# A change to a kernel

A Trainium2 kernel in raw Bass. Each change is traced through the code before it is run; then its result is given, and at the end why.

## The inputs

From the reference program:

~~~python
D_MODEL = 1024
BATCH = 1
SEQ = 128
DEPTH = 1
DEC_BATCH = 1
DEC_SEQ = 1024
PAST_LEN = 128
GRID_W = 64
CHUNK = 128
EPS = 1e-6
SSD_HEADS = 8
SSD_HEADDIM = 64
SSD_WIDTH = SSD_HEADS * SSD_HEADDIM
SSD_GROUPS = 2
SSD_STATE = 128
SSD_CONV = 5
XBC_DIM = SSD_WIDTH + 2 * SSD_GROUPS * SSD_STATE
RET_HEADS = 8
RET_KDIM = 64
RET_VDIM = 64
RET_QK_WIDTH = RET_HEADS * RET_KDIM
RET_V_WIDTH = RET_HEADS * RET_VDIM
ROPE_BASE = 10000.0
MIX_WIDTH = SSD_WIDTH + RET_V_WIDTH
PROJ_WIDTH = SSD_WIDTH + XBC_DIM + 2 * SSD_HEADS + 2 * RET_QK_WIDTH + 2 * RET_V_WIDTH
PEER_HEADS = 8
PEER_NKEYS = 128
PEER_EXPERTS = PEER_NKEYS * PEER_NKEYS
PEER_QDIM = 256
PEER_HALF = PEER_QDIM // 2
PEER_TOPK = 16
PEER_BLOCK = 128
kernel_name = 'hybrid_ssd_retention_peer_diffusion_step'
~~~

The reference program's inputs, by name, type and shape:

~~~text
x_prompt: float32 [1, 128, 1024]
x_sample: float32 [1, 1024, 1024]
state_ssd_fwd: float32 [1, 1, 8, 64, 128]
state_ssd_bwd: float32 [1, 1, 8, 64, 128]
state_ret_fwd: float32 [1, 1, 8, 64, 64]
state_ret_bwd: float32 [1, 1, 8, 64, 64]
c: float32 [1, 1024]
c_ctx: float32 [1024]
w_mod: float32 [1, 1024, 6144]
b_mod: float32 [1, 6144]
ln1_w: float32 [1, 1024]
w_in: float32 [1, 1024, 3600]
conv_w: float32 [1, 5, 1024]
conv_b: float32 [1, 1024]
dt_bias_f: float32 [1, 8]
dt_bias_b: float32 [1, 8]
a_log_f: float32 [1, 8]
a_log_b: float32 [1, 8]
d_skip: float32 [1, 8]
ssm_norm_w: float32 [1, 512]
ret_logit_f: float32 [1, 8]
ret_logit_b: float32 [1, 8]
ret_gn_w: float32 [1, 512]
ret_gn_b: float32 [1, 512]
w_out: float32 [1, 1024, 1024]
ln2_w: float32 [1, 1024]
peer_wq: float32 [1, 1024, 2048]
peer_keys: float32 [1, 8, 2, 128, 128]
peer_u: float32 [1, 16384, 1024]
peer_v: float32 [1, 16384, 1024]
lnf_w: float32 [1024]
~~~

## The kernel

This version passes the check below. Parts that the changes do not touch are left out, as marked.

~~~python
from contextlib import ExitStack
import numpy as np
import concourse.bass as bass
from concourse import mybir
F32 = mybir.dt.float32
F32R = mybir.dt.float32r
U32 = mybir.dt.uint32
ALU = mybir.AluOpType
ACT = mybir.ActivationFunctionType
AXX = mybir.AxisListType.X
UPTO = 99
P = 128
# ... lines 13 to 16 left out
GT = 3
DENSE = NT - GT
TE = DENSE * P
HEADS = 8
HD = 64
# ... lines 22 to 28 left out
NKEY = 128
TOPK = 16
NSEL = HEADS * TOPK
# ... lines 32 to 133 left out
def norm_transpose(nc, g, v):
    with ExitStack() as ctx:
# ... lines 136 to 155 left out
        def tiles(eng, body):
            body(0, 0, 0)
            with eng.Fori(0, (NT - 1) // 2) as i:
# ... lines 159 to 161 left out
        def _(act):
# ... lines 163 to 166 left out
            def body(t, s, seq):
                act.wait_ge(turned, t + 1)
                for k in range(H):
                    a = act.activation(g.hT[:, k, bass.ds(t * P, P)], g.ps[4 * s + k // 4][:, (k % 4) * P:(k % 4 + 1) * P],
# ... lines 171 to 174 left out
        def _(dve):
# ... lines 176 to 190 left out
            def evac(t, s, seq):
                dve.wait_ge(turned, t + 1)
                for k in range(H, KD):
                    a = dve.tensor_scalar(g.hT[:, k, bass.ds(t * P, P)], g.ps[4 * s + k // 4][:, (k % 4) * P:(k % 4 + 1) * P],
# ... lines 195 to 199 left out
            with dve.Fori(0, (NT - 1) // 2 - 1) as i:
# ... lines 201 to 226 left out
def project_in(nc, g):
# ... lines 228 to 233 left out
    with ExitStack() as ctx:
# ... lines 235 to 268 left out
        def groups(eng, body):
            body(0, 0)
            with eng.Fori(0, 2) as i:
# ... lines 272 to 274 left out
        def _(pool):
# ... lines 276 to 285 left out
            with pool.Fori(0, NB // 2 - 1) as i:
# ... lines 287 to 294 left out
        def _(sp):
# ... lines 296 to 303 left out
            with sp.Fori(0, NB // 2) as i:
# ... lines 305 to 332 left out
        def _(pe):
            with pe.Fori(0, NB // 2) as i:
# ... lines 335 to 374 left out
        def _(act):
# ... lines 376 to 382 left out
            for q in range(T // TG):
                cols = slice(q * TG, (q + 1) * TG)
                act.activation(h_hi[:, :, cols], g.hT[:, :, cols], ACT.Copy).then_inc(h_hi_ready, 1)
# ... lines 386 to 407 left out
            with act.Fori(0, NB // 2 - 1) as i:
# ... lines 409 to 434 left out
        def _(dve):
# ... lines 436 to 443 left out
            for q in range(T // TG):
                cols = slice(q * TG, (q + 1) * TG)
                dve.wait_ge(h_hi_ready, q + 1)
                dve.tensor_tensor(g.hT_lo[:, :, cols], g.hT[:, :, cols], f(h_hi[:, :, cols]), ALU.subtract).then_inc(h_lo_ready, 1)
# ... lines 448 to 465 left out
            with dve.Fori(0, NB // 2 - 1) as i:
# ... lines 467 to 603 left out
    mm = pe.matmul(bank[:], g.eye[:], g.mask[:, q // 2], start=True, stop=False, skip_group_check=True)
    for h in range(4):
        mm = pe.matmul(bank[:, h * P:(h + 1) * P], g.cum[:, r, 4 * q + h:4 * q + h + 1].broadcast_to([P, P]), g.ident[:],
                       start=False, stop=(h == 3), skip_group_check=True)
# ... lines 608 to 615 left out
def chunk_terms(nc, g):
    QK, V = slice(0, 2 * W_), 2 * W_
    with ExitStack() as ctx:
# ... lines 619 to 713 left out
        def _(dve):
# ... lines 715 to 718 left out
            def turn(n):
# ... lines 720 to 733 left out
            turn(0)
            for n in range(NT):
# ... lines 736 to 741 left out
                if n + 1 < NT:
                    turn(n + 1)
# ... lines 744 to 835 left out
def mix_tokens(nc, g):
    with ExitStack() as ctx:
        sb = lambda n, s, d=F32: ctx.enter_context(nc.sbuf_tensor(n, s, d))
        pair = lambda n, s: [sb(f"{n}{i}", s) for i in range(2)]
        sems = []
        sem = lambda n: new_sem(nc, ctx, f"mx_{n}", sems)
        rec, cfr, qT, c_in = pair("mxrec", [P, 3 * W_]), pair("mxcfr", [HD, W_]), pair("mxqT", [HD, HEADS, P]), pair("mxC", [P, 2, P])
        zg, xt = pair("mxzg", [P, 2 * W_]), pair("mxx", [P, D])
        sf, sr = pair("sf", [P, W_]), pair("sr", [HD, HEADS, 2, HD])
# ... lines 845 to 847 left out
        ycat, yT = pair("ycat", [P, 2 * W_]), sb("yT", [P, KD, P])
# ... lines 849 to 916 left out
        def _(act):
# ... lines 918 to 927 left out
            def normed(n, banks, many):
                act.wait_ge(turned, n + 1)
                for k in range(many):
                    z = act.activation(g.hT[:, k, n * P:(n + 1) * P], g.ps[banks + k // 4][:, (k % 4) * P:(k % 4 + 1) * P],
# ... lines 932 to 961 left out
        def _(dve):
# ... lines 963 to 1052 left out
            for k in range(4, KD):
                z = dve.tensor_scalar(g.hT[:, k, (NT - 1) * P:T], g.ps[1][:, (k % 4) * P:(k % 4 + 1) * P],
# ... lines 1055 to 1057 left out
        def _(pe):
# ... lines 1059 to 1078 left out
            def turn(n, banks):
# ... lines 1080 to 1084 left out
            for n in range(NT):
# ... lines 1086 to 1102 left out
                if n:
                    turn(n - 1, 4)
            turn(NT - 1, 0)
# ... lines 1106 to 1121 left out
def score_lists(nc, g):
    CH = ((0, GT * P), (GT * P, GT * P + TE // 2), (GT * P + TE // 2, T))
    f = lambda ap: ap.bitcast(F32)
    with ExitStack() as ctx:
# ... lines 1126 to 1142 left out
        halves = lambda j: (g.hT[:, j, 0:GT * P], g.hT[:, j, GT * P:T])
# ... lines 1144 to 1168 left out
                act.activation(g.h_hi[:, k, :], many, ACT.Copy).then_inc(h_hi_ready, 1)
            split_w(1)
            for j in range(NL):
                for c, (a, b) in enumerate(CH):
                    act.wait_ge(q_done, 3 * j + c + 1)
                    if c == 0 and j >= 2:
                        act.wait_ge(s_done, 3 * (j - 1))
                    act.activation(qT[j % 2][:, a:b], g.ps[3 * (j % 2) + c][:, 0:b - a], ACT.Copy).then_inc(q_copied, 1)
                if j >= 1:
                    copy_scores(j - 1)
                if j + 2 < NL:
                    split_w(j + 2)
            copy_scores(NL - 1)
            for q in range(GT):
                for i in range(2):
                    act.wait_ge(turned, 2 * q + i + 1)
                    act.activation(g.hrow[:, q, i * 512:(i + 1) * 512], g.ps[2 * q + i][:], ACT.Copy).then_inc(rows_copied, 1)
            for e in range(2):
                act.wait_ge(g.u_loaded[e], 16)
                act.activation(g.u_hi[e][:], g.uw[e][:], ACT.Copy).then_inc(g.u_hi_ready, 1)
        @block.gpsimd
        def _(pool):
            for j in range(NL):
                pool.wait_ge(w_hi_ready, j + 1)
                pool.tensor_tensor(w_lo[j % 2][:], w[j % 2][:], f(w_hi[j % 2][:]), ALU.subtract).then_inc(w_lo_ready, 1)
            for e in range(2):
                pool.wait_ge(g.u_hi_ready, e + 1)
                pool.tensor_tensor(g.u_lo[e][:], g.uw[e][:], f(g.u_hi[e][:]), ALU.subtract).then_inc(g.u_lo_ready, 1)
        @block.vector
        def _(dve):
            own = Chain(dve, chain)
            for k in range(KD):
                few, many = halves(k)
                dve.wait_ge(h_hi_ready, k + 1)
                dve.tensor_tensor(hg_lo[:, k, :], few, f(hg_hi[:, k, :]), ALU.subtract)
                dve.tensor_tensor(g.h_lo[:, k, :], many, f(g.h_hi[:, k, :]), ALU.subtract).then_inc(h_lo_ready, 1)
            for j in range(NL - 1):
                dve.wait_ge(s_copied, 3 * j + 3)
                top_rounds(dve, own.link, pad, lambda t: sc[j % 2][:, t * P:(t + 1) * P], lambda t: g.best[:, t, j, :],
                           lambda t: g.place[:, t, j * TOPK:(j + 1) * TOPK], NT)
                dve.sem_inc(searched, 1)
        @block.tensor
        def _(pe):
            def query(j):
                pe.wait_ge(w_lo_ready, j + 1)
                for c, (a, b) in enumerate(CH):
                    if j >= 2:
                        pe.wait_ge(q_copied, 3 * (j - 2) + c + 1)
                    for k in range(KD):
                        if j == 0 and c == 0:
                            pe.wait_ge(h_lo_ready, k + 1)
                        hi, lo = ((hg_hi[:, k, :], hg_lo[:, k, :]) if c == 0 else
                                  (g.h_hi[:, k, a - GT * P:b - GT * P], g.h_lo[:, k, a - GT * P:b - GT * P]))
                        for i, (x, h) in enumerate(((w_hi, hi), (w_hi, lo), (w_lo, hi))):
                            mm = pe.matmul(g.ps[3 * (j % 2) + c][:, 0:b - a], x[j % 2][:, k, :], h, start=(k == 0 and i == 0),
                                           stop=(k == KD - 1 and i == 2))
                    mm.then_inc(q_done, 1)
            def score(j):
                pe.wait_ge(q_copied, 3 * j + 3)
                for m in range(3):
                    if 3 * j + m >= 2:
                        pe.wait_ge(s_copied, 3 * j + m - 1)
                    for i in range(3):
                        t = 3 * m + i
                        mm = pe.matmul(g.ps[6 + (3 * j + m) % 2][:, i * P:(i + 1) * P], qT[j % 2][:, t * P:(t + 1) * P], keys[:, j, :],
                                       start=True, stop=True)
                    mm.then_inc(s_done, 1)
            query(0)
            pe.wait_ge(keys_in, 16)
            for j in range(1, NL):
                query(j)
                score(j - 1)
            score(NL - 1)
            pe.wait_ge(q_copied, 3 * NL)
            for q in range(GT):
                for i in range(2):
                    for k in range(4):
                        mm = pe.transpose(g.ps[2 * q + i][:, k * P:(k + 1) * P], g.hT[:, 4 * i + k, q * P:(q + 1) * P], g.ident[:])
                    mm.then_inc(turned, 1)
NE = NKEY
# ... lines 1249 to 1257 stand in the diff
HALF = TE // 2
def slots_between(n, a, b, e):
    done = lambda x: n * min(max(x - a, 0), b - a) // (b - a)
    return range(done(e), done(e + 1))
def u_rows_by(e):
    return U1 + (GT * NSEL - U1) * min(max(e + 1 - H1, 0), H2 - H1) // (H2 - H1)
def row_slot(n):
    if n < U1:
        return n % RING1, n // RING1 + 1, n - RING1
# ... lines 1267 to 1275 stand in the diff
        sb = lambda n, s, d=F32: ctx.enter_context(nc.sbuf_tensor(n, s, d))
        sems = []
        sem = lambda n: new_sem(nc, ctx, f"hg_{n}", sems)
        psem = lambda n, k=2: [sem(f"{n}{i}") for i in range(k)]
        pair = lambda n, s, d=F32: [sb(f"{n}{i}", s, d) for i in range(2)]
        uw, u_hi, u_lo = g.uw, g.u_hi, g.u_lo
        so = pair("so", [P, HALF])
        sel3, iota, pad = sb("sel3", [P, 3, TE]), sb("iota", [P, P]), sb("hgpad", [P, 1])
        cand = g.big[:, 4608:6656].rearrange("p (h a b) -> p h a b", h=HEADS, a=TOPK)
        hit = g.big[:, 6656:8704].rearrange("p (s a) -> p s a", a=TOPK)
        placef = g.big[:, 8704:8960].rearrange("p (h s k) -> p h s k", s=2, k=TOPK)
        ab = g.big[:, 8960:9216].bitcast(U32).rearrange("p (s k) -> p s k", s=2)
        abf = g.big[:, 9216:9472].rearrange("p (s k) -> p s k", s=2)
        top = g.big[:, 9472:9600].rearrange("p (h k) -> p h k", h=HEADS)
        pos = g.big[:, 9600:9728].bitcast(U32)
        idx = g.big[:, 9728:9728 + 2 * T].rearrange("p (t s k) -> p t s k", s=2, k=NSEL)
        topv = g.big[:, 9728 + 2 * T:9728 + 3 * T].rearrange("p (t k) -> p t k", t=NT)
# ... lines 1293 to 1299 stand in the diff
        top_ready, exp_done, sel_ready, turned, sel_copied = sem("top"), sem("exp"), sem("sel"), sem("turned"), sem("selc")
        hot_ready, pair_ready, prod, copied, g_stored = sem("hot"), sem("pair"), sem("prod"), sem("copied"), psem("gst")
        picked, row_loaded, dots_done, gelu_done, added = sem("picked"), g.hg_rows, sem("dots"), sem("gelu"), sem("added")
        chain = sem("chain")
        i16 = iota[:, 0:TOPK].unsqueeze(1).broadcast_to([P, NSEL, TOPK])
        spread = lambda s: placef[:, :, s, :].unsqueeze(2).broadcast_to([P, HEADS, TOPK, TOPK])
        ctx.callback(clear_sems, nc, sems)
        block = ctx.enter_context(nc.Block())
        @block.sync
        def _(sp):
            sp.dma_start(iota[:], g.iota_d).then_inc(small, 16)
            sp.sem_inc(so_stored[0], 16)
            sp.sem_inc(so_stored[1], 16)
            def store(e, b):
                sp.wait_ge(act_done, e * 2 + b + 1)
                sp.dma_start(g.s_d[bass.ds(e, 1), :, b * HALF:(b + 1) * HALF].rearrange("o p t -> p (o t)"), so[b][:]).then_inc(so_stored[b], 16)
            def load(e, s):
                sp.wait_ge(u_lo_ready, e - 1)
                sp.dma_start(uw[s][:], g.u_T[bass.ds(e, 1)].rearrange("o p k c -> p (o k) c")).then_inc(u_loaded[s], 16)
            load(2, 0)
            load(3, 1)
            with sp.Fori(0, NE // 2 - 2) as j:
                for s in range(2):
                    for b in range(2):
                        store(j * 2 + s, b)
                    load(j * 2 + (s + 4), s)
            for e in range(NE - 4, NE):
                for b in range(2):
                    store(e, b)
            for b in range(2):
                sp.wait_ge(so_stored[b], 16 * (NE + 1))
        @block.scalar
        def _(act):
            def split_u(e, s, j):
                act.wait_ge(u_loaded[s], j * 16 + 16)
                act.activation(u_hi[s][:], uw[s][:], ACT.Copy).then_inc(u_hi_ready, 1)
            def gelu_half(e, s, b):
                act.wait_ge(s_done, e * 2 + b + 1)
                act.wait_ge(so_stored[b], e * 16 + 16)
                act.activation(so[b][:], g.ps[4 + 2 * s + b][:, 0:HALF], ACT.Gelu_apprx_tanh).then_inc(act_done, 1)
            def gelu(e, s):
                gelu_half(e, s, 0)
                gelu_half(e, s, 1)
# ... lines 1343 to 1349 stand in the diff
            plain(1, 1, 0)
            with act.Fori(1, H1 // 2 - 1) as j:
                plain(j * 2, 0, j)
                plain(j * 2 + 1, 1, j)
            act.wait_ge(top_ready, 1)
            act.activation(topv, topv, ACT.Exp).then_inc(exp_done, 1)
            plain(H1 - 2, 0, H1 // 2 - 1)
            plain(H1 - 1, 1, H1 // 2 - 1)
            for d in range(DENSE):
                act.wait_ge(turned, d + 1)
                act.activation(sel3[:, :, d * P:(d + 1) * P], g.ps[d % 4][:, 0:3 * P].rearrange("p (c t) -> p c t", c=3),
                               ACT.Copy).then_inc(sel_copied, 1)
            def evacuate(d, q):
                r, s, t = d * PER + q, (q // 4) % 2, (q % 4) * G
                if q % 4 == 0:
                    act.wait_ge(g_stored[s], d * 32 + (q // 8) * 16 + 16)
                for b in range(2):
                    act.wait_ge(prod, r * 2 + b + 1)
                    act.activation(out[s].rearrange("p (c t) -> p t c", t=CT)[:, t + b * (G // 2):t + (b + 1) * (G // 2), :],
                                   g.ps[2 * (q % 2) + b][:].rearrange("p (t c) -> p t c", c=P), ACT.Copy).then_inc(copied, 1)
            def put_gates(r, s):
                act.wait_ge(hot_ready, r * 2 + 1)
# ... lines 1372 to 1391 stand in the diff
            act.activation(g.dots, g.dots, ACT.Gelu_apprx_tanh).then_inc(gelu_done, 1)
            plain(H2 + 1, 1, H2 // 2)
            with act.Fori(H2 // 2 + 1, NE // 2 - 1) as j:
                plain(j * 2, 0, j)
                plain(j * 2 + 1, 1, j)
            gelu(NE - 2, 0)
            gelu(NE - 1, 1)
            for s in range(2):
                act.wait_ge(g_stored[s], 16 * (CHUNKS // 2 + 1))
        @block.gpsimd
        def _(pool):
            def gather(n):
                slot, _, last = row_slot(n)
                if n < GT * NSEL and n % NSEL == 0:
                    pool.wait_ge(picked, n // NSEL + 1)
                if n == U1:
                    pool.wait_ge(sel_copied, DENSE)
                if last >= GT * NSEL:
                    pool.wait_ge(added, last - GT * NSEL + 1)
                elif last >= 0:
                    pool.wait_ge(dots_done, last + 1)
                m = n - GT * NSEL
                table, q, i = (g.u_rows, n // NSEL, n % NSEL) if m < 0 else (g.v_rows, m % GT, m // GT)
                pool.indirect_dma_start(rows[slot], None, table, bass.IndirectOffsetOnAxis(ap=g.pick[q][:, i:i + 1], axis=0)).then_inc(row_loaded[slot], 16)
            def low(e):
# ... lines 1417 to 1432 stand in the diff
            link = own.link
            def dot(n):
                slot, many, _ = row_slot(n)
                dve.wait_ge(row_loaded[slot], 16 * many)
                z = dve.tensor_tensor_reduce(rows[slot], rows[slot], g.hrow[:, n // NSEL], 1.0, 0.0, ALU.mult, ALU.add, g.dots[:, n // NSEL, n % NSEL:n % NSEL + 1])
                z.then_inc(dots_done, 1)
            def dots(n, many):
                for i in range(n, min(n + many, GT * NSEL)):
                    dot(i)
                return n + many
            def choose(t, n, many):
                dve.tensor_copy(placef.rearrange("p h s k -> p (h s) k"), g.place[:, t])
                b4 = g.best[:, t].rearrange("p (h s) k -> p h s k", s=2)
                link(dve.tensor_tensor(cand, b4[:, :, 0, :].unsqueeze(3).broadcast_to([P, HEADS, TOPK, TOPK]),
                                       b4[:, :, 1, :].unsqueeze(2).broadcast_to([P, HEADS, TOPK, TOPK]), ALU.add))
                n = dots(n, many // 4)
                top_rounds(dve, link, pad, lambda i: cand[:, i].rearrange("p a b -> p (a b)"), lambda i: top[:, i, :],
                           lambda i: pos[:, i * TOPK:(i + 1) * TOPK], HEADS)
                n = dots(n, many - 3 * (many // 4))
                dve.tensor_tensor(topv[:, t].rearrange("p (h k) -> p h k", h=HEADS), top, top[:, :, 0:1].broadcast_to([P, HEADS, TOPK]), ALU.subtract)
                dve.tensor_scalar(ab[:, 0], pos, 4, None, ALU.logical_shift_right)
                link(dve.tensor_scalar(ab[:, 1], pos, 15, None, ALU.bitwise_and))
                link(dve.tensor_copy(abf, ab))
                h4 = hit.rearrange("p (h k) a -> p h k a", h=HEADS)
                for s in range(2):
                    link(dve.tensor_tensor(hit, abf[:, s].unsqueeze(2).broadcast_to([P, NSEL, TOPK]), i16, ALU.is_equal))
                    link(dve.tensor_tensor(h4, h4, spread(s), ALU.mult))
                    link(dve.tensor_reduce(idx[:, t, s], hit, AXX, ALU.add))
                    n = dots(n, many // 4)
                return n
            top_rounds(dve, link, pad, lambda t: g.late[:, t * P:(t + 1) * P], lambda t: g.best[:, t, NL - 1, :],
                       lambda t: g.place[:, t, (NL - 1) * TOPK:NL * TOPK], NT)
            dve.wait_ge(small, 16)
            n = 0
            for t in range(NT):
                n = choose(t, n, 0 if t < 1 else (U1 * t // (NT - 1) - U1 * (t - 1) // (NT - 1)))
                if t < GT:
                    link(dve.tensor_scalar(first[:, t], idx[:, t, 0], float(NKEY), None, ALU.mult))
                    link(dve.tensor_tensor(g.pick[t], first[:, t], idx[:, t, 1], ALU.add))
                    dve.sem_inc(picked, 1)
            assert n == U1
            dve.sem_inc(top_ready, 1)
            dve.wait_ge(exp_done, 1)
            every = topv.rearrange("p t k -> p (t k)").rearrange("p (l k) -> p l k", k=TOPK)
            link(dve.tensor_reduce(den, every, AXX, ALU.add))
            link(dve.reciprocal(den, den))
            link(dve.tensor_tensor(every, every, den.unsqueeze(2).broadcast_to([P, NT * HEADS, TOPK]), ALU.mult))
            for q in range(GT):
                z = dve.tensor_copy(g.gate01[q], topv[:, q])
            link(z)
            dve.sem_inc(sel_ready, 1)
            dve.wait_ge(sel_copied, DENSE)
            dve.wait_ge(dots_done, U1)
            numbers = iota[:].unsqueeze(1).broadcast_to([P, G, P])
            def group(r):
                s = r % R
                if r >= R:
                    dve.wait_ge(prod, 2 * (r - R) + 2)
                for i, hot in enumerate((one[s], two[s])):
                    z = dve.tensor_tensor(hot, numbers, sel3[:, i, r * G:(r + 1) * G].unsqueeze(2).broadcast_to([P, G, P]), ALU.is_equal)
                    z.then_inc(hot_ready, 1)
            for d in range(DENSE):
                for k in range(BODY):
                    e = H1 + d * BODY + k
                    many = u_rows_by(e) - u_rows_by(e - 1)
                    group(d * PER + 2 * k)
                    n = dots(n, many // 2)
                    group(d * PER + 2 * k + 1)
                    n = dots(n, many - many // 2)
            assert n == GT * NSEL
            dve.wait_ge(gelu_done, 1)
            for q in range(GT):
                link(dve.tensor_tensor(g.dots[:, q], g.dots[:, q], g.gate01[q], ALU.mult))
            for n in range(V1):
                q, i = n % GT, n // GT
                slot, many, _ = row_slot(GT * NSEL + n)
                dve.wait_ge(row_loaded[slot], 16 * many)
                if n < GT:
                    z = dve.tensor_scalar(g.hrow[:, q], rows[slot], g.dots[:, q, i:i + 1], None, ALU.mult)
                else:
                    dve.wait_ge(added, n - GT + 1)
                    z = dve.scalar_tensor_tensor(g.hrow[:, q], rows[slot], g.dots[:, q, i:i + 1], g.hrow[:, q], ALU.mult, ALU.add)
                z.then_inc(added, 1)
        @block.tensor
        def _(pe):
            def half(e, s, b, first=False):
                if b == 0:
                    pe.wait_ge(u_lo_ready, e + 1)
                if not first:
                    pe.wait_ge(act_done, e * 2 + (b - 3))
                for k in range(KD):
                    for i, (u, h) in enumerate(((u_hi, g.h_hi), (u_hi, g.h_lo), (u_lo, g.h_hi))):
                        mm = pe.matmul(g.ps[4 + 2 * s + b][:, 0:HALF], u[s][:, k, :], h[:, k, b * HALF:(b + 1) * HALF],
                                       start=(k == 0 and i == 0), stop=(k == KD - 1 and i == 2))
                mm.then_inc(s_done, 1)
# ... lines 1528 to 1541 stand in the diff
            hidden(1, 1, True)
            with pe.Fori(1, H1 // 2) as j:
                hidden(j * 2, 0)
                hidden(j * 2 + 1, 1)
            pe.wait_ge(sel_ready, 1)
            for d in range(DENSE):
                if d >= 4:
                    pe.wait_ge(sel_copied, d - 3)
                for c, x in enumerate((idx[:, GT + d, 0], idx[:, GT + d, 1], topv[:, GT + d])):
# ... lines 1551 to 1562 stand in the diff
VA = (GT * NSEL - V1) * 4 // 7
VB = GT * NSEL - V1 - VA
def outputs(nc, g):
    RING, TA, TB = 4, 3, DENSE - 3
    N = 2 * NE
    f = lambda ap: ap.bitcast(F32)
    with ExitStack() as ctx:
        sb = lambda n, s, d=F32: ctx.enter_context(nc.sbuf_tensor(n, s, d))
        sems = []
        sem = lambda n: new_sem(nc, ctx, f"ou_{n}", sems)
        psem = lambda n, k=RING: [sem(f"{n}{i}") for i in range(k)]
        vw, v_lo = zip(*(twin(nc, ctx, f"vw{i}", [P, D]) for i in range(RING)))
        a, a_lo = zip(*(twin(nc, ctx, f"ga{i}", [P, TA * P]) for i in range(RING)))
        v_hi, a_hi = ([sb(f"{n}{i}", [P, w], F32R) for i in range(RING)] for n, w in (("v_hi", D), ("a_hi", TA * P)))
        gt = [sb(f"gt{i}", [P, TA * P // CT, RING * CT]) for i in range(2)]
        ya, x = sb("ya", [P, TA, D]), sb("fnx", [P, NT, D])
        g2, lnf, junk, ss = sb("g2", [P, 2, D]), sb("lnfw", [P, D]), sb("fnjunk", [P, D]), sb("fnss", [P, NT])
        rows = [g.hT[:, i, 0:D] for i in range(NU)]
        v_loaded, a_loaded, row_loaded = psem("vl"), psem("al"), g.ou_rows
        g_loaded, tile_done = psem("gl", 2), sem("tile")
        v_hi_ready, v_lo_ready, a_ready, a_hi_ready, a_lo_ready, o_done = (
            sem(n) for n in ("vhi", "vlo", "a", "ahi", "alo", "o"))
        added, ya_done, small, ms_ready, root_done, chain, fin, stored = (
            sem(n) for n in ("added", "ya", "small", "ms", "root", "chain", "fin", "st"))
        ctx.callback(clear_sems, nc, sems)
        block = ctx.enter_context(nc.Block())
        span = lambda p: (0, TA * P) if p == 0 else (TA * P, TE)
        bank = lambda p, t: 2 * ((p * TA + t) % 4)
        @block.sync
        def _(sp):
            def gates(p, e, s):
                c0, c1 = span(p)
                sp.dma_start(gt[s][:, 0:(c1 - c0) // CT, :], g.gates_d[c0 // CT:c1 // CT, :, bass.ds(e, RING), :].rearrange("j p b t -> p j (b t)")).then_inc(g_loaded[s], 16)
            def loads(p, e, i, last=False):
                c0, c1 = span(p)
                for s in range(RING):
                    sp.wait_ge(o_done, p * NE + e + (s + 1))
                    if s == RING - 1 and not last:
                        gates(p, e + RING, 1 - i)
                    elif s == RING - 1 and p == 0:
                        gates(1, 0, 1 - i)
                    one = bass.ds(e + s, 1)
                    sp.dma_start(vw[s][:], g.peer_v[:, one, :].rearrange("p o d -> p (o d)")).then_inc(v_loaded[s], 16)
                    sp.dma_start(a[s][:, 0:c1 - c0], g.s_d[one, :, c0:c1].rearrange("o p t -> p (o t)")).then_inc(a_loaded[s], 16)
            gates(0, 0, 0)
            for p in range(2):
                with sp.Fori(0, NE // RING // 2 - 1) as j:
                    loads(p, j * (2 * RING), 0)
                    loads(p, j * (2 * RING) + RING, 1)
                loads(p, NE - 2 * RING, 0)
                loads(p, NE - RING, 1, True)
            for t in range(NT):
                sp.wait_ge(fin, t + 1)
                r = (3, 4, 5, 0, 1, 2, 6, 7, 8)[t]
                sp.dma_start(g.y_all[r * P:(r + 1) * P, :], x[:, r]).then_inc(stored, 16)
            sp.wait_ge(stored, 16 * NT)
        @block.scalar
        def _(act):
            def ready(p, e, j, which):
                c0, c1 = span(p)
                for s in which:
                    act.wait_ge(v_loaded[s], j * 16 + (p * NE // RING + 1) * 16)
                    act.activation(v_hi[s][:], vw[s][:], ACT.Copy).then_inc(v_hi_ready, 1)
                    act.wait_ge(a_ready, p * NE + e + (s + 1))
                    act.activation(a_hi[s][:, 0:c1 - c0], a[s][:, 0:c1 - c0], ACT.Copy).then_inc(a_hi_ready, 1)
            with act.Fori(0, NE // RING // 2) as j:
                ready(0, j * RING, j, range(RING))
            for dst, src in ((x[:], g.x1_d.rearrange("(t p) d -> p t d", p=P)), (g2[:, 0], bcast_rows(g.mod_d[0, 5 * D:6 * D])),
                             (g2[:, 1], bcast_rows(g.mod_d[1, 5 * D:6 * D])), (lnf[:], bcast_rows(g.lnf))):
                act.dma_start(dst, src).then_inc(small, 16)
            with act.Fori(NE // RING // 2, NE // RING) as j:
                ready(0, j * RING, j, range(RING))
            ready(1, 0, 0, range(RING - 1))
            act.wait_ge(o_done, RING + NE)
            for m in range(2 * TA):
                act.activation(ya[:, m // 2, (m % 2) * 512:(m % 2 + 1) * 512], g.ps[m][:], ACT.Copy).then_inc(ya_done, 1)
            ready(1, 0, 0, range(RING - 1, RING))
            with act.Fori(1, NE // RING - 2) as j:
                ready(1, j * RING, j, range(RING))
            act.wait_ge(ms_ready, 1)
            act.activation(ss[:, 0:6], ss[:, 0:6], ACT.Sqrt).then_inc(root_done, 1)
            with act.Fori(NE // RING - 2, NE // RING) as j:
# ... lines 1645 to 1655 left out
        def _(dve):
# ... lines 1657 to 1664 left out
            def gated(p, e):
                c0, c1 = span(p)
                n, s = p * NE + e, e % RING
# ... lines 1668 to 1682 left out
            for e in range(NE):
                gated(0, e)
                for n in slots_between(VA, 0, NE, e):
                    add_row(n)
            dve.wait_ge(small, 64)
            for e in range(NE):
# ... lines 1689 to 1722 left out
        def _(pe):
            pe.sem_inc(o_done, RING)
            def products(p, e, first=False, last=False):
                for s in range(RING):
                    pe.wait_ge(v_lo_ready, p * NE + e + (s + 1))
                    pe.wait_ge(a_lo_ready, p * NE + e + (s + 1))
# ... lines 1729 to 1749 left out
            for p in range(2):
                products(p, 0, True)
                with pe.Fori(1, NE // RING - 1) as j:
                    products(p, j * RING)
                if p == 0:
                    products(p, NE - RING, last=True)
            last_blocks()
def program(nc, g, ctx):
# ... lines 1758 to 1765 left out
    g.ps = [ctx.enter_context(nc.psum_tensor(f"ps{i}", [P, 512], F32)) for i in range(8)]
# ... lines 1767 to 1769 left out
    g.hT, g.hT_lo = twin(nc, ctx, "hT", [P, KD, T])
# ... lines 1771 to 1774 left out
    with ExitStack() as mixer:
# ... lines 1776 to 1778 left out
        with ExitStack() as masks:
# ... lines 1780 to 1782 left out
            flat = g.hT[:].rearrange("p k t -> p (k t)")
# ... lines 1784 to 1789 left out
    with ExitStack() as peer:
        g.hrow_at = nc.sbuf_base
        g.hrow = peer.enter_context(nc.sbuf_tensor("hrow", [P, GT, D], F32))
        g.dots = peer.enter_context(nc.sbuf_tensor("dots", [P, GT, NSEL], F32))[:]
        g.pick = [g.hT[:, q, D:T].bitcast(U32) for q in range(GT)]
        g.gate01 = [g.hT[:, GT + q, D:T] for q in range(GT)]
        with ExitStack() as wide:
            sb = lambda n, s, d=F32: wide.enter_context(nc.sbuf_tensor(n, s, d))
            g.h_hi, g.h_lo = sb("h_hi", [P, KD, TE], F32R), sb("h_lo", [P, KD, TE], F32R)
# ... lines 1799 to 1807 left out
def rope_tables():
# ... lines 1809 to 1813 left out
    for half, pos in enumerate((t // 64, t % 64)):
        ang = (pos.astype(np.float32)[:, None] * inv[None, :]).astype(np.float32)
        out[P:, half, 0:16] = out[P:, half, 16:32] = np.cos(ang.astype(np.float64))
        out[P:, half, 32:48] = np.sin(ang.astype(np.float64))
    return np.concatenate([out[:, :, 0:32].reshape(T, 64), out[:, :, 32:].reshape(T, 32)], 1)
def kernel(**inputs):
# ... lines 1820 to 1867 left out
    scratch = {"mod_d": (2, 6 * D), "xbc_d": (XBC, T), "tok_d": (T, TC), "rec_d": (T, 3 * W_), "cfr_d": (NT, HD, W_), "q_d": (NT, HD, HEADS, P), "x1_d": (T, D),
               "gates_d": (CHUNKS, P, NKEY, CT), "s_d": (NKEY, P, TE)}
# ... lines 1870 to 1880 left out
    turn = lambda a: f(a.reshape(-1, HEADS, HD).transpose(1, 2, 0)[None, None])
    return (f(y[None, :P]), f(y[None, P:]), turn(r["ssd_f_out"]), turn(r["ssd_b_out"]), turn(r["ret_f_out"]), turn(r["ret_b_out"]))
~~~

## The check

Each version is built for the chip and then run in the instruction-level simulator with its race detector on. The run must end, and the outputs must be finite and agree with the reference within bounds. A version can fail by a data race, a semaphore race, a deadlock, NaN or inf, wrong values, a read of memory that it has not written, or a refusal by the build. The simulator fills memory that was never written with NaN and refuses most reads of bytes that still belong to an earlier tile.

## Change 1, to the kernel above

~~~diff
--- before.py
+++ after.py
@@ -1249,9 +1249,9 @@
 H1, BODY = 64, 8
 H2 = H1 + DENSE * BODY
 NU = 8
-RING1, RING2 = 8, 12
+RING1, RING2 = 8, 10
 U1 = 144
-LEAD = 8
+LEAD = 4
 V1 = 48
 CT = 32
 CHUNKS = TE // CT
@@ -1267,9 +1267,9 @@
     s, c = (n - U1) % RING2, (n - U1) // RING2
     if s < 8:
         return 8 + s, c + 1, n - RING2 if c else U1 - 1
-    return s - 4, U1 // RING1 + c + 1, n - RING2 if c else U1 - 1
+    return s - 2, U1 // RING1 + c + 1, n - RING2 if c else U1 - 1
 def hidden_and_gates(nc, g):
-    G, R = 8, 2
+    G, R = 8, 3
     PER = P // G
     f = lambda ap: ap.bitcast(F32)
     with ExitStack() as ctx:
@@ -1293,7 +1293,7 @@
         den = g.big[:, 9728 + 3 * T:9728 + 3 * T + NT * HEADS]
         first = g.big[:, 13312:13312 + GT * NSEL].rearrange("p (q k) -> p q k", q=GT)
         out = [g.big[:, i * P * CT:(i + 1) * P * CT] for i in range(2)]
-        one, two = ([g.hT[:, 2 * i + s, 0:G * P].rearrange("p (g c) -> p g c", c=P) for s in range(R)] for i in range(2))
+        one, two = ([g.hT[:, R * i + s, 0:G * P].rearrange("p (g c) -> p g c", c=P) for s in range(R)] for i in range(2))
         rows = [g.hT[:, i, 0:D] for i in range(RING1)] + [g.big[:, 8192 + i * D:8192 + (i + 1) * D] for i in range(8)]
         small, u_loaded, so_stored = sem("small"), g.u_loaded, psem("so")
         u_hi_ready, u_lo_ready, s_done, act_done = g.u_hi_ready, g.u_lo_ready, sem("s"), sem("act")
@@ -1343,7 +1343,7 @@
             def plain(e, s, j):
                 gelu(e, s)
                 split_u(e + 2, s, j + 1)
-            act.sem_inc(copied, 2 * R)
+            act.sem_inc(copied, 4)
             act.sem_inc(g_stored[0], 16)
             act.sem_inc(g_stored[1], 16)
             plain(0, 0, 0)
@@ -1372,20 +1372,20 @@
                 for q in range(G):
                     z = act.activation(one[s][:, q], one[s][:, q], ACT.Identity, scale=sel3[:, 2, r * G + q:r * G + q + 1])
                 z.then_inc(pair_ready, 1)
-            put_gates(0, 0)
-            put_gates(1, 1)
+            for r in range(R):
+                put_gates(r, r)
             for d in range(DENSE):
                 for k in range(BODY):
                     e, s = d * BODY + (H1 + k), k % 2
                     for b in range(2):
-                        q = 2 * k + b
-                        evacuate(d, q)
-                        if d * PER + q + R < TE // G:
-                            put_gates(d * PER + q + R, q % R)
+                        evacuate(d, 2 * k + b)
                         gelu_half(e, s, b)
                     split_u(e + 2, s, d * (BODY // 2) + (H1 + k) // 2 + 1)
+                    for r in range(d * PER + 2 * k, d * PER + 2 * k + 2):
+                        if r + R < TE // G:
+                            put_gates(r + R, r % R)
                     if k % 2 == 1:
-                        act.wait_ge(copied, d * (2 * PER) + 4 * (k + 1) + 2 * R)
+                        act.wait_ge(copied, d * (2 * PER) + 4 * (k + 1) + 4)
                         act.dma_start(g.gates_d[bass.ds(d * 4 + k // 2, 1)].rearrange("o p b t -> p (o b t)"), out[k // 2 % 2]).then_inc(g_stored[k // 2 % 2], 16)
             plain(H2, 0, H2 // 2)
             act.wait_ge(dots_done, GT * NSEL)
@@ -1417,16 +1417,16 @@
                 pool.wait_ge(u_hi_ready, e + 1)
                 pool.tensor_tensor(u_lo[e % 2][:], uw[e % 2][:], f(u_hi[e % 2][:]), ALU.subtract).then_inc(u_lo_ready, 1)
             for e in range(NE):
-                if e < H1:
+                if e < H1 - 1:
                     turn = slots_between(U1, 6, H1 - 4, e)
                 else:
-                    turn = range(min(u_rows_by(e - 1) + (LEAD if e > H1 else 0), GT * NSEL), min(u_rows_by(e) + LEAD, GT * NSEL))
+                    turn = range(min(u_rows_by(e) + (LEAD if e >= H1 else 0), GT * NSEL), min(u_rows_by(e + 1) + LEAD, GT * NSEL))
+                if e + 2 < NE:
+                    low(e + 2)
                 for n in turn:
                     gather(n)
                 for n in slots_between(V1, H2 - 1, NE - 2, e):
                     gather(GT * NSEL + n)
-                if e + 2 < NE:
-                    low(e + 2)
         @block.vector
         def _(dve):
             own = Chain(dve, chain)
@@ -1528,14 +1528,14 @@
             def hidden(e, s, first=False):
                 half(e, s, 0, first)
                 half(e, s, 1, first)
-            def product(d, q):
+            def product(d, q, pair):
                 r = d * PER + q
                 pe.wait_ge(hot_ready, r * 2 + 2)
                 pe.wait_ge(pair_ready, r + 1)
                 for b in range(2):
                     pe.wait_ge(copied, r * 2 + b + 1)
                     for c in range(G // 2):
-                        mm = pe.matmul(g.ps[2 * (q % 2) + b][:, c * P:(c + 1) * P], one[q % R][:, b * (G // 2) + c], two[q % R][:, b * (G // 2) + c],
+                        mm = pe.matmul(g.ps[2 * (q % 2) + b][:, c * P:(c + 1) * P], one[pair][:, b * (G // 2) + c], two[pair][:, b * (G // 2) + c],
                                        start=True, stop=True)
                     mm.then_inc(prod, 1)
             hidden(0, 0, True)
@@ -1551,12 +1551,14 @@
                     mm = pe.transpose(g.ps[d % 4][:, c * P:(c + 1) * P], x, g.ident[:])
                 mm.then_inc(turned, 1)
             pe.wait_ge(sel_copied, DENSE)
-            with pe.Fori(0, DENSE) as d:
-                for k in range(BODY):
-                    e, s = d * BODY + (H1 + k), k % 2
-                    for b in range(2):
-                        product(d, 2 * k + b)
-                        half(e, s, b)
+            with pe.Fori(0, DENSE // R) as m:
+                for c in range(R):
+                    d = m * R + c
+                    for k in range(BODY):
+                        e, s = d * BODY + (H1 + k), k % 2
+                        for b in range(2):
+                            product(d, 2 * k + b, (c * PER + 2 * k + b) % R)
+                            half(e, s, b)
             with pe.Fori(H2 // 2, NE // 2) as j:
                 hidden(j * 2, 0)
                 hidden(j * 2 + 1, 1)
~~~

### Trace

1. Hunks in order.
 - Constants: `RING2` 12→10, `LEAD` 8→4. These touch the gather slots and the gather schedule.
 - `row_slot`: the tail slots become `s - 2`. `R` 2→3.
 - `one`, `two`: `g.hT[:, R * i + s, 0:G * P]`, now six hT planes.
 - ACT: `copied` is primed with the constant 4. `put_gates` is primed for r = 0, 1, 2 and is moved after `split_u`. The DMA's wait uses `+ 4`.
 - Pool: the branch point is `H1 - 1`, the range is shifted by one e, and `low(e + 2)` comes before the gathers.
 - PE: `product` takes `pair`. The Fori runs over `DENSE // R` with three d per body.

2. Sizes. `SEQ` + `DEC_SEQ` = 1152 = T, so NT = 9, DENSE = 6, TE = 768, PER = 16, NSEL = 128, and there are 96 groups. KD is 8 (D = 1024 over 128), so hT has planes 0..7. `one` takes planes 0, 1, 2 and `two` takes 3, 4, 5, columns 0:1024. `pick` and `gate01` sit in columns D:T, so they are disjoint from both. No SBUF tensor grows.

3. Do gathered rows still land in planes 0..5 while hots live there? For n ≥ 144, s = (n-144) % 10. s < 8 gives slots 8..15, which are in `big` from column 8192. s = 8, 9 gives slots 6, 7. Planes 4 and 5 are therefore no longer in the second ring. For n < 144 all of 0..7 are used, but the DVE runs `dve.wait_ge(dots_done, U1)` before `group(0)`, and dot 143 can only follow its loaded row. That wait covers planes 2 and 5, which group 2 writes without any prod wait.

4. Row counts. Slots 6 and 7 receive 144/8 = 18 rows first, then `U1 // RING1 + c + 1` = 19 at c = 0. n=152 → slot 6, count 19. n=162 → slot 6, count 20. Slots 8..15 start at 1. Reuse: n=152 and 153 have last = 143, so they wait for dots_done 144. n=154 has last = 144 and waits for 145. For V rows, n=384 gives s = 0, c = 24, last = 374, dots_done 375. n=394 has last = 384 and waits for added 1. Each semaphore thus has one DMA in flight per slot, which is what the Trainium skill asks for in its DMA engine page. `rows` has 16 entries and the highest slot is 15.

5. Does the gather schedule cover every n once? `u_rows_by(e)` = 144 + 5(e-63) from e=63. Before that, `slots_between(U1, 6, 60, e)` finishes 144 at e=59, and e = 60..62 give nothing. e=63: range(144+0, 149+4) = 144..152. e=64: range(153, 158). e=65: range(158, 163). e=110: range(383, 384). e=111: range(384, 384), empty. No gap, no repeat.

6. The second phase now starts at e=63. Can gather 144 overwrite live `idx` or `topv` in `big`? `if n == U1: pool.wait_ge(sel_copied, DENSE)` stands before it. sel_copied 6 follows the six sets of transposes, which follow sel_ready, which follows the `gate01` copies. The slots start at 8192 and `out` ends at 8192. The bytes are free.

7. Group ring. group(r) for r ≥ 3 waits for prod 2(r-3)+2: r=3 → 2, r=95 → 186, both halves of product r-3. That product had waited for `pair_ready`, so ACT's in-place write to `one` is ordered too. `put_gates(r + R, r % R)`: r=0 → (3, 0); r=92 → (95, 2), and 95 % 3 = 2. ACT's own sel3 is read as a scale pointer only after hot_ready, and the DVE waited for sel_copied 6 before producing that.

8. PE's pair index. d = 3m + c, so r = 48m + 16c + q, and 48m drops out modulo 3. m=0, c=0, q=0: 0. m=0, c=1, q=0: r=16, pair 1, 16%3 = 1. m=1, c=2, q=15: r=95, pair 47%3 = 2, 95%3 = 2. The trips cover d = 0..5 and e = 64..111. Everything taken from m is linear: wait values only. Buffer picks are Python integers.

9. Product banks are still 2(q%2)+b, so reuse is two groups back. With 4 primed, product r half b waits for 2r+b+1: the primed 4 plus 2(r-2)+b+1 evacuations. r=2, b=0: 5 means evacuation (0, 0). The old `2 * R` was 4 too. DMA at d=0, k=1: waits for 8+4 = 12, eight evacuations of groups 0..3. Last: 160+32+4 = 196 = 192+4. Exact.

10. Could ACT's moved `put_gates` deadlock with pool and DVE? Before the loop, put_gates(2) needs group(2), so dots 144..148. Those rows come at pool e=63, after `low(65)`, which needs u_hi_ready 66 from plain(63), already past on ACT. Satisfied.
 Trip i=0: put_gates(4) needs group(4), which the DVE reaches after dots 149..153. Row 153 is gathered at e=64, behind `low(66)`, which needs u_hi_ready 67. ACT issues split_u(66) before put_gates in the same trip, so it arrives.

11. General trip i. put_gates(2i+4) needs dots up to 144+5(i+2)-1. Pool at e=64+i reaches 144+5(i+2)+3, after low(66+i), fed by ACT's split_u(66+i) before the gates. The last such gather waits for dot 147+5i, in DVE trip i behind group(2i+1), whose prod wait is product 2i-2, of the previous trip. Middle, i=20: gather up to 257 needs dot 247, behind group 41, behind product 38. End, i=46: put_gates(95) needs dots 379, 380, gathered by e=109. No cycle.

12. Does PE get its gates in time? product(2i) needs put_gates(2i), issued in trip i-2. product(2i+1) needs the one of trip i-1. For i=0 and i=1, groups 0..2 are primed and group 3 comes from trip 0. ACT never waits in trip i for gates that it issues later. half(65+i) needs low(65+i) from pool e=63+i, whose gathers need only dots of DVE trip i-1. This closes.

13. Earlier phase with low first: top_ready needs dots up to 143, gathered by e=59 after low(61), which needs split_u(61) in plain(59). ACT runs to plain(61) before waiting for top_ready. No hold-up. low(e+2) overwrites u_lo of e only after u_hi_ready e+3, and ACT's split follows gelu(e), hence s_done 2e+2, so PE has finished reading.

14. Tail. V rows: e=111 gathers 3, 112 to 6, 113 to 9, 114 to 12. n=9 needs dots_done 384. n=10 needs added 1, after gelu_done, after plain(112) and dots_done 384. plain(112) needs low(112), issued at e=110; plain(113) stands after gelu_done. Pool blocking at e=114 has already issued low(116). Beyond gelu_done and the DVE's own earlier work, its added n needs only row n. No cycle.

15. Store waits: d=0, q=8 waits for g_stored[0] 32: primed 16 plus the DMA issued at k=1, which depends on put_gates up to group 6; by step 11 it arrives. The creation of `g.hg_rows` and the setup of `g.big` are left out; neither changes.

16. Weighing: ring indices, counts, bank reuse and the three-way circle of ACT, Pool and DVE all agree with the printed lines. The riskiest new access is the DVE's write of `two` into hT planes 4 and 5, formerly gather slots. It is closed by `dve.wait_ge(dots_done, U1)` with `return s - 2`. The tightest progress point is row 153 against put_gates(4), closed by `split_u` standing before the gate loop. A pass is the forecast.

Verdict before the run: it passes the check (chance of passing: 90 in 100).

### Result

The version passed the check. It also gave the right result on a Trainium2 chip.

## Why change 1 passed

A near version failed with a data race:

~~~text
PsumBankConflict: PSUM bank conflict (core 0): PE WRITE(ps0) and the earlier Activation READ(ps0) both use PSUM bank 0, partitions 0-31, and nothing orders them: the earlier instruction is Activation instruction #889 and engine PE is only synchronized with Activation instructions through #888.
Prior Instruction I-8895 : ACT Activation wait:S[hg_prod]>=1 out=[dt.float32@big_set:[[16384, 128], [1, 4], [32, 128]]] in=[dt.float32@ps0_set:[[512, 128], [1, 512]], 0, 1, 0] func=ActivationFunctionType.Copy  update:S[hg_copied]++1
[cut]
~~~

From that version to this one:

~~~diff
--- before.py
+++ after.py
@@ -1344,5 +1344,5 @@
                 gelu(e, s)
                 split_u(e + 2, s, j + 1)
-            act.sem_inc(copied, 2 * R)
+            act.sem_inc(copied, 4)
             act.sem_inc(g_stored[0], 16)
             act.sem_inc(g_stored[1], 16)
@@ -1386,5 +1386,5 @@
                             put_gates(r + R, r % R)
                     if k % 2 == 1:
-                        act.wait_ge(copied, d * (2 * PER) + 4 * (k + 1) + 2 * R)
+                        act.wait_ge(copied, d * (2 * PER) + 4 * (k + 1) + 4)
                         act.dma_start(g.gates_d[bass.ds(d * 4 + k // 2, 1)].rearrange("o p b t -> p (o b t)"), out[k // 2 % 2]).then_inc(g_stored[k // 2 % 2], 16)
             plain(H2, 0, H2 // 2)
~~~

The place where this could most easily have broken is the credit on `copied`. The change raises `R` from 2 to 3, and `R` counts the hot buffers. The PSUM banks are still chosen by `g.ps[2 * (q % 2) + b]`, so the banks hold two groups whatever `R` is.

Before it writes, `product` runs `pe.wait_ge(copied, r * 2 + b + 1)`. With `act.sem_inc(copied, 4)`, group 2, half 0 waits for 5. That is the credit plus evacuation (0, 0), the ACT read of `ps0`.

The near version kept `2 * R`, which is now 6, so that wait was met with no evacuation done. Its message shows the result: a PE write of `ps0` unordered against Activation #889, whose `wait:S[hg_prod]>=1` and `hg_copied` update mark it as that first evacuation. The PE instruction is not printed; it is likely the first matmul of group 2.

The `+ 4` in the DMA's wait must move with the credit. At d=0, k=1 it asks for 12, which is 4 plus the eight evacuations of groups 0 to 3. A credit of 4 with the old `+ 2 * R` would ask for 14, which is ten evacuations where ACT has issued eight (not run).

The passing kernel had `2 * R` too, and R = 2 made it 4. The rule, that two engines on one bank and quadrant need an order, comes from the message and the PSUM skill page, which calls it a hardware error.

The trace in hindsight. Step 9 decided it: "4 primed" against banks reused "two groups back", with r=2, b=0 waiting for 5 and the last DMA for 196 = 192+4. Recounting the rings, gather ranges, pair indices and waits gives the same numbers; Step 16 named planes 4 and 5 as the riskiest access, while the near run failed at the credit that step 9 had checked. The pass settles, for the simulator's run, the progress arguments of steps 10 to 15; the separate chip run gave the right result. Step 15 left the setup of `g.big` and `g.hg_rows` to lines not printed.

To carry over. When a change alters a ring's depth constant, check each semaphore credit and wait offset built from it against the buffer it guards; here the hot buffers became three while the PSUM banks stayed at two groups.
